# A change to a kernel

A Trainium2 kernel in raw Bass. Each change is traced through the code before it is run; then its result is given, and at the end why.

## The inputs

From the reference program:

~~~python
D_MODEL = 1024
BATCH = 1
SEQ = 256
DEPTH = 2
MEM_LEN = 256
MLA_HEADS = 8
MLA_NOPE_DIM = 64
MLA_ROPE_DIM = 32
MLA_V_DIM = 64
Q_LORA_RANK = 384
KV_LORA_RANK = 256
ROPE_THETA = 10000.0
DIL_HEADS = 8
DIL_HEAD_DIM = 64
DIL_PATTERNS = ((128, 1), (512, 4), (2048, 16))
N_BUCKETS = 32
MAX_DISTANCE = 2048
X_HEADS = 4
X_HEAD_DIM = D_MODEL // X_HEADS
D_FF = 4 * D_MODEL
Q_BLOCK = 128
EPS = 1e-6
MLA_WIDTH = MLA_HEADS * MLA_V_DIM
DIL_WIDTH = DIL_HEADS * DIL_HEAD_DIM
MIX_WIDTH = MLA_WIDTH + DIL_WIDTH
MLA_QK_DIM = MLA_NOPE_DIM + MLA_ROPE_DIM
IN_WIDTH = Q_LORA_RANK + KV_LORA_RANK + MLA_ROPE_DIM + 3 * DIL_WIDTH
DEPTH_2 = 1
D_MIX = D_MODEL
HEAD_DIM = 64
SG_WIDTH = D_MIX // 2
SG_GROUPS = SG_WIDTH // HEAD_DIM
SG_CHUNK = 128
NSA_WIDTH = D_MIX - SG_WIDTH
NSA_HEADS = NSA_WIDTH // HEAD_DIM
NSA_KV_HEADS = 2
NSA_GROUP = NSA_HEADS // NSA_KV_HEADS
KV_WIDTH = NSA_KV_HEADS * HEAD_DIM
N_BRANCH = 3
CMP_BLOCK = 32
CMP_STRIDE = 16
CMP_HIDDEN = 256
SLC_BLOCK = 64
def setup_inputs(seed=0):
    out = dict(first_inputs(seed))
    for name, value in second_inputs(seed + 1).items():
        if name != "x":
            out[name + "_2"] = value
    return out
def setup_inputs(seed=0):
    import zlib
    import numpy as np
    out = dict(_drawn_inputs(seed))
    spreads = {}
    factors = {'norm_mix_g_2': 2.695,
     'sg_ln_g_2': 8.0,
     'sg_ln_b_2': 8.0,
     'sg_b_2': 2.82,
     'q_norm_g_2': 8.0,
     'k_norm_g_2': 8.0,
     'cmp_b1_2': 8.0,
     'cmp_b2_2': 8.0,
     'mix_out_g_2': 3.217,
     'norm_mem_g_2': 8.0,
     'mem_kv_norm_g_2': 8.0,
     'mem_q_norm_g_2': 8.0,
     'mem_k_norm_g_2': 8.0,
     'norm_ffn_g_2': 7.173}
    for name, (base, spread) in spreads.items():
        noise = np.random.default_rng([zlib.crc32(name.encode()), seed]).standard_normal(out[name].shape)
        drawn = base * np.exp(spread * noise) if base else spread * noise
        out[name] = __import__('jax').numpy.asarray(drawn.astype(out[name].dtype))
    for name, factor in factors.items():
        out[name] = (out[name] * factor).astype(out[name].dtype)
    return out
~~~

## The kernel

This version passes the check below. Parts that the changes do not touch are left out, as marked.

~~~python
from contextlib import ExitStack
import numpy as np
import concourse.bass as bass
from concourse import mybir
F32 = mybir.dt.float32
F32R = mybir.dt.float32r
I32 = mybir.dt.int32
ALU = mybir.AluOpType
ACT = mybir.ActivationFunctionType
AX = mybir.AxisListType
P = 128
T = 256
TI = T // P
D = 1024
KD = D // P
EPS = 1e-6
DEPTH = 2
# ... lines 18 to 24 left out
HEADS = 8
# ... lines 26 to 33 left out
C_IDENT, C_SEL, C_BLOCK, C_CAUSAL = 0, 128, 256, 384
C_ONEHOT = 640
C_COL = 1152
C_CMP = 1160
C_PART = 1224
C_END = 1228
# ... lines 40 to 76 left out
N_MIX, N_MEM, N_KV, N_FFN, N_B1, N_MQ, N_MK, N_SGB, N_Q, N_K, N_B2, N_POS, N_ROWS = (
    0, 8, 16, 24, 32, 36, 37, 38, 46, 47, 50, 52, 84)
N_CMP = 15
# ... lines 80 to 91 left out
TE_ORDER = (
# ... lines 93 to 100 left out
    + [("slab", s) for s in range(20, 24)] + [("stat", 2), ("pair", 24), ("stat", 3), ("slab", 26),
     ("scores", 12), ("scores", 13), ("slab", 27), ("turn", 12), ("turn", 13), ("scores", 14), ("scores", 15),
     ("pv", 12), ("pv", 13), ("turn", 14), ("turn", 15),
     ("half", 28), ("pv", 14), ("pv", 15), ("half", 29), ("rest", 28), ("rest", 29), ("slab", 30), ("slab", 31),
     ("stat", 4), ("pair", 32), ("stat", 5)]
# ... lines 106 to 128 stand in the diff
    + [("out", 0)] + [("slab", s) for s in range(51, 55)] + [("out", 1)] + [("slab", s) for s in range(55, 59)]
# ... lines 130 to 157 left out
def bank_uses_2():
    uses = []
    for kind, n in TE_ORDER_2:
# ... lines 161 to 172 left out
        elif kind == "cpv":
# ... lines 174 to 181 stand in the diff
def o_bank_2(u):
    if u < 12:
# ... lines 184 to 190 stand in the diff
    "step", "y_evac", "cin", "cin_lo", "sgw_masked", "mem_inv", "hs_rstd", "hs_done", "ch_rows", "ch_evac", "ch_poly", "ch_g",
    "ch_lo", "kc_evac", "neg_rstd", "g_poly", "g_out", "ln_center", "ln_done", "vblk", "c_biased", "c_ready",
# ... lines 193 to 206 left out
    for first, name, signal, done in ((12, "xk", "xkv_evac", 1), (16, "xv", "xkv_evac", 5), (20, "mix", "a_evac", 1),
                                      (24, "xq", "z_evac", 17), (28, "xo", "a_evac", 5)):
# ... lines 209 to 216 left out
    for kind, n in TE_ORDER:
        if kind in ("slab", "half"):
# ... lines 219 to 252 left out
def build(nc, A, out):
    ctx = ExitStack()
    with ctx:
        def sem(name):
            return ctx.enter_context(nc.semaphore(name))
        def sb(name, shape, dt=F32, on=ctx):
            return on.enter_context(nc.sbuf_tensor(name, shape, dt))
# ... lines 260 to 267 left out
        cst = sb("cst", [P, C_END])
        toep = sb("toep", [P, HEADS, T])
        rope = sb("rope", [P, T])
# ... lines 271 to 279 left out
        root = sb("root", [P, 2 * T + 64])
# ... lines 281 to 283 left out
        row_inv = sb("row_inv", [P, 48])
        small = sb("small", [P, 16])
# ... lines 286 to 289 left out
        with early:
            q_t = sb("q_t", [P, HEADS, T], on=early)
            k_t = sb("k_t", [P, HEADS, T], on=early)
            v_mla = sb("v_mla", [P, TI, 512], on=early)
            v_dil = sb("v_dil", [P, TI, 512], on=early)
# ... lines 295 to 297 left out
            kx_t = sb("kx_t", [P, KD, T], on=early)
            vx = sb("vx", [P, TI, D], on=early)
            head_sq = sb("head_sq", [P, 2, 512], on=early)
# ... lines 301 to 305 left out
        sig = {name: sem(name) for name in PER}
# ... lines 307 to 321 left out
        once = {name: sem("b2_" + name) for name in ONCE}
        def value(name, layer, n):
            return layer * PER[name] + (n + (PER[name] if name in CREDIT else 0))
        ident = cst[:, C_IDENT:C_IDENT + P]
        sel = cst[:, C_SEL:C_SEL + P]
        ones = sb("ones", [P, P])
        causal = cst[:, C_CAUSAL:C_CAUSAL + T]
        eps = cst[:, C_COL + 4:C_COL + 5]
        def twice(ap):
            return ap.unsqueeze(1).broadcast_to([ap.shape[0], 2, T])
        def halves(bank):
            return bank.rearrange("p (a t) -> p a t", a=2)
# ... lines 334 to 416 left out
        def split_hi(act, layer, s):
            loads = s // RAW + 1 + (second(layer) and s >= 3)
            act.wait_ge(raw_loaded[s % RAW], layer * (16 * 32) + 16 * loads)
            if 64 * layer + s >= RING:
                act.wait_ge(sig["slab_used"], value("slab_used", layer, s - RING + 1))
            pieces = split_views_2 if second(layer) else split_views
            views = pieces(s if s < 64 else 0, w_hi[:, slot(layer, s)], raw[:, s % RAW])
            for n, (d, r) in enumerate(views):
                ins = act.activation(d, r, ACT.Copy)
            ins.then_inc(sig["slab_hi"], 1)
        def split_lo(dve, layer, s):
            dve.wait_ge(sig["slab_hi"], value("slab_hi", layer, s + 1))
            sp = s if s < 64 else 0
            pieces = split_views_2 if second(layer) else split_views
            for (d, r), (h, _) in zip(pieces(sp, w_lo[:, slot(layer, s)], raw[:, s % RAW]),
                                      pieces(sp, w_hi[:, slot(layer, s)], raw[:, s % RAW])):
                ins = dve.tensor_tensor(d, r, h.bitcast(F32), ALU.subtract)
            ins.then_inc(sig["slab_lo"], 1)
# ... lines 435 to 441 left out
        def bank(use, layer=0):
            return banks[(INDEX_2 if second(layer) else INDEX)[use] % N_BANKS]
# ... lines 444 to 543 left out
        def v2(name, n):
            return value(name, DEPTH, n)
# ... lines 546 to 552 left out
        ch_x, ch_y, ch_z = rope[:, 0:120], rope_q[:, 0:120], rope_k[:, 0:120]
        ln_rows = flat(toep)[:, 0:1024].rearrange("p (b n) -> p b n", b=2)
# ... lines 555 to 559 left out
        gates = rope[:, 128:176].rearrange("p (i h b) -> p i h b", i=TI, b=3)
        coef = rope[:, 176:224].rearrange("p (b i h) -> p b i h", b=3, i=TI)
        c_max, c_sum = rope_q[:, 128:144], rope_q[:, 144:160]
        ln_stat, mem_stat = rope_q[:, 176:182], rope_q[:, 182:186]
        ab_stat, neg_rstd = rope_q[:, 186:190], rope_q[:, 190:192]
        c_p = flat(qk_dil)[:, 0:512].rearrange("p (v a) -> p v a", v=2)
        c_pt = flat(qk_dil)[:, 512:1024].rearrange("p (v i t) -> p v i t", v=2, i=TI)
        c_z = flat(qk_dil)[:, 1024:1280].rearrange("p (v a) -> p v a", v=2)
# ... lines 568 to 573 stand in the diff
        block = ctx.enter_context(nc.Block())
        @block.sync
        def _(sp):
            for name in CREDIT:
                sp.sem_inc(sig[name], PER[name])
            sp.dma_start(ident, A["shape_constants"][:, C_IDENT:C_IDENT + P]).then_inc(i_load["ident"], 16)
            sp.dma_start(q_t[:, :, :].rearrange("p a b -> p (a b)").rearrange("p (i n) -> p i n", i=TI),
                         A["x"][0].rearrange("(i p) n -> p i n", p=P)).then_inc(i_load["x"], 16)
            sp.dma_start(k_t[:, :, :].rearrange("p a b -> p (a b)").rearrange("p (i n) -> p i n", i=TI),
                         A["mem"][0].rearrange("(i p) n -> p i n", p=P)).then_inc(i_load["mem"], 16)
# ... lines 584 to 681 left out
        def _(act):
# ... lines 683 to 732 left out
            def load_table(func):
                act.activation(small[:, 12:13], eps, func)
# ... lines 735 to 756 left out
            def causal_exps(layer, u):
                i, heads, kt = (unit_2 if second(layer) else unit)(u % 6)
                exps(layer, u, len(heads), P * kt, 16 * (u // 6) + 8 * i + heads[0], step=heads.step)
# ... lines 760 to 766 left out
            def turned_out(layer, u):
                act.wait_ge(sig["p_turned"], value("p_turned", layer, u + 1))
                if u >= PT_RING:
                    act.wait_ge(sig["pv"], value("pv", layer, u - PT_RING + 1))
                act.activation(p_t[:, u % PT_RING, :], bank(f"turn{u}", layer)[:, :], ACT.Copy)\
                    .then_inc(sig["pt_a"], 1)
# ... lines 773 to 915 left out
                split_hi(act, layer, 66)
# ... lines 917 to 927 stand in the diff
                act.wait_ge(once["ch_poly"], kind + 1)
                act.activation(ch_y[:, c], ch_z[:, c], ACT.Tanh, scale=GELU_B).then_inc(once["ch_tanh"], 1)
                act.wait_ge(once["ch_g"], kind + 1)
                act.activation(ch_hi[:, c], ch_z[:, c], ACT.Copy, scale=0.5).then_inc(once["ch_hi"], 1)
            def gelu_in(b):
                dst = (v_dil if b < 2 else vx)[:, :, 256 * (b % 2):256 * (b % 2) + 256]
                act.wait_ge(sig["slab_used"], v2("slab_used", 12 + b))
# ... lines 935 to 942 left out
            def gelu_tanh(b):
                act.wait_ge(once["g_poly"], b + 1)
                act.activation(gelu_part[b % 2], gelu_part[b % 2], ACT.Tanh, scale=GELU_B)\
                    .then_inc(once["g_tanh"], 1)
            def ab_squares(n):
                if n:
                    act.wait_ge(once["ab_var"], n)
                src = (a_tok if n < 2 else b_tok)[:, n % 2]
                act.activation(flat(rstd_c), src, ACT.Square, accum_out=ab_stat[:, n:n + 1])\
                    .then_inc(once["ab_var"], 1)
            def ab_root(n):
                act.wait_ge(once["ab_var"], 2 * n + 2)
                c = slice(2 * n, 2 * n + 2)
                act.activation(ab_stat[:, c], ab_stat[:, c], ACT.Sqrt, scale=1.0 / 512, bias=eps)\
                    .then_inc(once["ab_root"], 1)
            eps_64, eps_128, eps_4 = (cst[:, C_COL + c:C_COL + c + 1] for c in (5, 6, 7))
# ... lines 959 to 967 left out
            act.activation(mem_stat[:, 0:2], mem_stat[:, 0:2], ACT.Sqrt, scale=1.0 / D, bias=eps)\
                .then_inc(once["mem_root"], 1)
# ... lines 970 to 1021 stand in the diff
                    .then_inc(once["ln_var"], 1)
# ... lines 1023 to 1068 stand in the diff
                def ready(k):
# ... lines 1070 to 1077 left out
            root_of(DEPTH, 1, "stat1", T)
# ... lines 1079 to 1086 stand in the diff
            for u in (13, 15):
                turned_out(DEPTH, u)
# ... lines 1089 to 1108 left out
        def _(dve):
# ... lines 1110 to 1164 left out
            def bias_and_max(layer, u):
# ... lines 1166 to 1181 left out
            def turned_out(layer, u):
                dve.wait_ge(sig["p_turned"], value("p_turned", layer, u + 1))
                if u >= PT_RING:
                    dve.wait_ge(sig["pv"], value("pv", layer, u - PT_RING + 1))
                dve.tensor_copy(p_t[:, u % PT_RING, :], bank(f"turn{u}", layer)[:, :]).then_inc(sig["pt_v"], 1)
# ... lines 1187 to 1427 left out
            def then_next(ins):
# ... lines 1429 to 1439 stand in the diff
                        rr = rr.rearrange("p (a t) -> p a t", a=dst.shape[1])
                    ins = dve.scalar_tensor_tensor(dst, src, g_2[:, gain:gain + 1], rr, ALU.mult, ALU.mult)
                ins.then_inc(once["hs_done"], 1)
            def key_value(n):
                dve.wait_ge(sig["slab_used"], v2("slab_used", n + 2))
                b = bank(f"y{n + 1}", DEPTH)
                dve.tensor_tensor(k_t[:, n, :], b[:, 0:T], rstd[:, 0:T], ALU.mult)
                dve.tensor_tensor(v_mla[:, :, P * n:P * n + P], b[:, T:2 * T].rearrange("p (i c) -> p i c", i=TI),
                                  rstd[:, T:T + TI].unsqueeze(2).broadcast_to([P, TI, P]), ALU.mult)\
                    .then_inc(once["y_evac"], 1)
            def queries(n):
                dve.wait_ge(sig["slab_used"], v2("slab_used", n + 4))
                dve.tensor_tensor(q_t[:, 2 * n:2 * n + 2, :], halves(bank(f"y{n + 3}", DEPTH)[:, :]),
                                  twice(rstd[:, 0:T]), ALU.mult).then_inc(once["y_evac"], 1)
# ... lines 1454 to 1460 stand in the diff
                dve.tensor_tensor(x.rearrange("p (a n) -> p a n", a=2),
                                  bank(f"cht{kind}", DEPTH)[:, 0:60].rearrange("p (a n) -> p a n", a=2),
                                  g_2[:, N_B1 + 2 * kind:N_B1 + 2 * kind + 2].unsqueeze(2).broadcast_to([P, 2, 30]),
                                  ALU.add).then_inc(once["ch_evac"], 1)
                dve.wait_ge(once["ch_evac"], kind + 1)
# ... lines 1466 to 1471 stand in the diff
                dve.scalar_tensor_tensor(ch_lo[:, c], z, 0.5, ch_hi[:, c].bitcast(F32), ALU.mult, ALU.subtract)\
                    .then_inc(once["ch_lo"], 1)
            def gelu_poly(b):
                part = gelu_part[b % 2]
                x = (v_dil if b < 2 else vx)[:, :, 256 * (b % 2):256 * (b % 2) + 256]
                dve.wait_ge(once["g_square"], b + 1)
                then_next(dve.tensor_scalar(part, part, GELU_A, 1.0, ALU.mult, ALU.add))
                dve.tensor_tensor(part, part, x, ALU.mult).then_inc(once["g_poly"], 1)
            def gelu_out(b):
                x = (v_dil if b < 2 else vx)[:, :, 256 * (b % 2):256 * (b % 2) + 256]
                dve.wait_ge(once["g_tanh"], b + 1)
                dve.scalar_tensor_tensor(x, gelu_part[b % 2], 1.0, x, ALU.add, ALU.mult).then_inc(once["g_out"], 1)
            def per_head(ap):
                return ap.rearrange("p (h d) -> p h d", h=HEADS)
            def branch(i, o, weights, first):
                dst = b_tok[:, i] if first else o_tok[:, i, :]
                return dve.tensor_tensor(per_head(dst), per_head(o), weights.unsqueeze(2).broadcast_to([P, HEADS, 64]),
                                         ALU.mult)
            def attention_out(b):
# ... lines 1491 to 1501 left out
            def update(b, after, n, done, count):
                pair = x_t[:, 2 * b:2 * b + 2, :]
# ... lines 1504 to 1523 left out
            ins.then_inc(once["y_evac"], 1)
            dve.wait_ge(once["y_evac"], 1)
# ... lines 1526 to 1533 left out
            split_lo(dve, DEPTH, 4)
# ... lines 1535 to 1540 stand in the diff
            dve.tensor_tensor(cin_lo, cin, cin_hi.bitcast(F32), ALU.subtract).then_inc(once["cin_lo"], 1)
# ... lines 1542 to 1564 stand in the diff
                .then_inc(once["kc_evac"], 1)
            for v in range(2):
# ... lines 1567 to 1621 stand in the diff
                dve.tensor_tensor(c_p[:, v].rearrange("p (i j n) -> p i j n", i=TI, j=4),
                                  bank(f"cscores{v}", DEPTH)[:, 0:256].rearrange("p (i j n) -> p i j n", i=TI, j=4),
                                  cst[:, C_CMP:C_CMP + 64].rearrange("p (i n) -> p i n", i=TI).unsqueeze(2)
                                  .broadcast_to([P, TI, 4, 32]), ALU.add).then_inc(once["c_biased"], 1)
                dve.wait_ge(once["c_biased"], v + 1)
                then_next(dve.tensor_reduce(m, p3, AX.X, ALU.max, negate=True))
# ... lines 1628 to 1642 stand in the diff
            then_next(dve.tensor_scalar(c_sum, c_sum, 0.5, None, ALU.max))
            then_next(dve.reciprocal(c_sum, c_sum))
            for i in range(TI):
                ins = dve.tensor_tensor(coef[:, 0, i].rearrange("p (v j) -> p v j", v=2),
# ... lines 1647 to 1658 stand in the diff
                                  g_2[:, N_SGB:N_SGB + 8].unsqueeze(2).broadcast_to([P, 8, 64]), ALU.add)\
                    .then_inc(once["sgu_evac"], 1)
# ... lines 1661 to 1685 stand in the diff
                dve.wait_ge(once["ab_root"], n + 1)
                then_next(dve.reciprocal(ab_stat[:, c], ab_stat[:, c]))
                src = a_tok if n == 0 else b_tok
                for i in range(TI):
                    dve.scalar_tensor_tensor(src[:, i], src[:, i], ab_stat[:, 2 * n + i:2 * n + i + 1], out_gain[:, n],
# ... lines 1691 to 1701 stand in the diff
                update(b, "w", 0, "slab_used", 20 + b)
# ... lines 1703 to 1707 left out
            for n in range(2):
                dve.wait_ge(sig["slab_used"], v2("slab_used", 24 + n))
# ... lines 1710 to 1717 stand in the diff
                dve.tensor_reduce(neg_max[:, c:c + 2], halves(bank(f"scores{u}", DEPTH)[:, :]), AX.X, ALU.max,
# ... lines 1719 to 1746 left out
        def _(pe):
# ... lines 1748 to 1788 left out
            def stat(layer, n):
# ... lines 1790 to 1830 left out
            def scores(layer, u):
# ... lines 1832 to 1866 left out
            def pv(layer, u):
# ... lines 1868 to 1894 left out
            def slab(layer, s):
# ... lines 1896 to 1972 left out
            def pair(layer, s):
# ... lines 1974 to 1989 left out
            def stat_2(n):
# ... lines 1991 to 1994 left out
                    sum_tokens(DEPTH, b, n, False)
# ... lines 1996 to 2004 stand in the diff
                for m in range(2):
                    ins = pe.transpose(b[:, 30 * m:30 * m + 30], ch_rows[:, kind, P * m:P * m + P], ident[0:30, 0:30])
                ins.then_inc(once["ch_turned"], 1)
            def turn_token_weights(n):
# ... lines 2009 to 2012 left out
                ins.then_inc(once["sgw_turned"], 1)
            def turn_memory(n):
# ... lines 2015 to 2113 left out
            def slab_2(s):
# ... lines 2115 to 2178 left out
                elif s < 43:
                    wait = None
                    if s == 15:
                        def wait(k):
                            pe.wait_ge(sig["act_lo"], v2("act_lo", 8 + k + 1))
                    b = open_bank(pe, DEPTH, names[0])
                    if s == 19:
                        pe.wait_ge(sig["o_lo"], v2("o_lo", 4))
                    columns_slab(pe, DEPTH, s, b, *(o_parts if 19 <= s < 23 else act_parts), ready=wait)
                else:
                    n, c = divmod(s - 43, 4)
                    b = open_bank(pe, DEPTH, names[0]) if c == 0 else bank(f"down{n}", DEPTH)
                    if n == 0:
                        pe.wait_ge(sig["h_lo"], v2("h_lo", 4 * c + 4))
                    down_slab(DEPTH, s, b, c)
# ... lines 2194 to 2200 stand in the diff
            for kind, n in TE_ORDER_2:
# ... lines 2202 to 2220 left out
~~~

## The check

Each version is built for the chip and then run in the instruction-level simulator with its race detector on. The run must end, and the outputs must be finite and agree with the reference within bounds. A version can fail by a data race, a semaphore race, a deadlock, NaN or inf, wrong values, a read of memory that it has not written, or a refusal by the build. The simulator fills memory that was never written with NaN and refuses most reads of bytes that still belong to an earlier tile.

## Change 1, to the kernel above

~~~diff
--- before.py
+++ after.py
@@ -106,23 +106,20 @@
     + [("slab", s) for s in range(34, 64)] + [("stat", 6)])
 WARM = {("pair", 0): ("z0", 4), ("pair", 24): ("xq0", 3),
         ("pair", 32): ("up0", 3), }
-WARM_2 = {("pair", 0): ("y0", 4), ("hs", 1): ("hs1", 2), ("cht", 0): ("cht0", 3), ("slab", 9): ("gates", 10), ("slab", 10): ("kc", 4),
-          ("hs", 3): ("hs3", 3), ("slab", 11): ("g0", 2), ("pv", 1): ("g2", 3), ("scores", 8): ("scores8", 6),
-          ("mem", 2): ("mem2", 2), ("ot", 2): ("ot2", 10), ("slab", 19): ("w0", 2), ("hs", 6): ("hs6", 6),
-          ("scores", 12): ("scores12", 14), ("slab", 25): ("mo0", 2)}
+WARM_2 = {("pair", 0): ("y0", 4), ("ot", 2): ("ot2", 2), ("slab", 19): ("w0", 2), ("hs", 6): ("hs6", 6), ("hb", 6): ("hs6", 2),
+          ("scores", 12): ("scores12", 4), ("slab", 25): ("mo0", 2)}
 TE_ORDER_2 = (
-    [("pair", 0), ("stat", 0), ("slab", 2), ("slab", 3), ("slab", 4), ("hs", 0), ("sgw", 0), ("sgw", 1),
-     ("slab", 5), ("slab", 6), ("hs", 1), ("hs", 2), ("slab", 7), ("cht", 0), ("slab", 8), ("slab", 9), ("cht", 1),
-     ("slab", 10), ("hs", 3)]
-    + [("scores", u) for u in range(4)] + [("slab", 11), ("slab", 12), ("turn", 0), ("scores", 4), ("turn", 1),
-     ("pv", 0), ("scores", 5), ("turn", 2), ("pv", 1), ("slab", 13), ("turn", 3), ("pv", 2), ("turn", 4), ("pv", 3),
-     ("slab", 14), ("turn", 5), ("pv", 4), ("pv", 5)]
-    + [("vturn", 0), ("cscores", 0), ("cscores", 1)] + [("mem", b) for b in range(4)]
-    + [("scores", u) for u in range(6, 10)] + [("slab", 15), ("sgu", 0), ("sgu", 1), ("slab", 16), ("hs", 4), ("hs", 5),
-     ("cturn", 0), ("cpv", 0), ("cpv", 1), ("turn", 6), ("scores", 10), ("turn", 7), ("pv", 6), ("scores", 11),
-     ("turn", 8), ("pv", 7), ("slab", 17), ("turn", 9), ("pv", 8), ("turn", 10), ("pv", 9), ("turn", 11), ("pv", 10),
-     ("pv", 11), ("slab", 18)] + [("ot", b) for b in range(4)]
-    + [("slab", s) for s in range(19, 23)] + [("pair", 23), ("stat", 1), ("hs", 6), ("hs", 7)]
+    [("pair", 0), ("stat", 0), ("slab", 2), ("slab", 3), ("slab", 4), ("hs", 0), ("hs", 1), ("sgw", 0), ("sgw", 1),
+     ("slab", 5), ("hb", 0), ("hb", 1), ("hs", 2), ("slab", 6), ("hb", 2), ("cht", 0), ("slab", 7),
+     ("scores", 0), ("scores", 1), ("slab", 8), ("scores", 2), ("cht", 1), ("scores", 3), ("slab", 9), ("turn", 0), ("turn", 1),
+     ("slab", 10), ("scores", 4), ("pv", 0), ("scores", 5), ("pv", 1), ("turn", 2), ("turn", 3), ("slab", 11),
+     ("pv", 2), ("pv", 3), ("turn", 4), ("turn", 5), ("hs", 3), ("slab", 12), ("pv", 4), ("pv", 5), ("scores", 6),
+     ("scores", 7), ("vturn", 0), ("cscores", 0), ("slab", 13), ("cscores", 1), ("scores", 8), ("scores", 9), ("turn", 6)]
+    + [("mem", b) for b in range(4)] + [("slab", 14), ("scores", 10), ("turn", 7), ("pv", 6), ("pv", 7), ("cturn", 0),
+     ("slab", 15), ("cpv", 0), ("cpv", 1), ("scores", 11), ("turn", 8), ("turn", 9), ("slab", 16), ("hs", 4), ("pv", 8),
+     ("pv", 9), ("turn", 10), ("turn", 11), ("sgu", 0), ("sgu", 1), ("hb", 4), ("hs", 5), ("slab", 17), ("pv", 10),
+     ("pv", 11), ("hb", 5), ("slab", 18)] + [("ot", b) for b in range(4)]
+    + [("slab", s) for s in range(19, 23)] + [("pair", 23), ("stat", 1), ("hs", 6), ("hs", 7), ("hb", 6), ("hb", 7)]
     + [("scores", u) for u in range(12, 16)] + [("turn", 12), ("turn", 13), ("pv", 12), ("turn", 14), ("pv", 13),
      ("turn", 15), ("pv", 14), ("pv", 15)]
     + [("slab", 25), ("slab", 26), ("pair", 27), ("stat", 2)] + [("slab", s) for s in range(29, 51)]
@@ -174,8 +171,10 @@
             uses.append((f"oc{n}", "b_part", n + 1))
         elif kind == "mem":
             uses.append((f"mem{n}", "act_lo", 10 + 2 * n))
+        elif kind == "hb":
+            pass
         else:
-            signal = {"stat": "root", "sgw": "sgw_evac", "hs": "hs_root", "vturn": "vblk", "cht": "ch_evac",
+            signal = {"stat": "root", "sgw": "sgw_evac", "hs": "hs_done", "vturn": "vblk", "cht": "ch_evac",
                       "cscores": "c_biased", "sgu": "sgu_evac", "cturn": "cturn_evac", "ot": "o_lo", "out": "out_evac"}[kind]
             uses.append((f"{kind}{n}", signal, n + 1))
     return uses
@@ -184,7 +183,7 @@
         return o_bank(u)
     return 4 + (u - 12) // 2, u % 2 == 0, u % 2 == 1
 ONCE = [
-    "hs_mm", "ch_turned", "sgw_turned", "mem_turned", "vturned", "c_scores", "c_turned", "c_pv", "sgu_mm", "out_turned",
+    "hs_mm", "hs_spread", "ch_turned", "sgw_turned", "mem_turned", "vturned", "c_scores", "c_turned", "c_pv", "sgu_mm", "out_turned",
     "mem_scaled", "b_sum",
     "cin_hi", "mem_sum", "mem_root", "hs_square", "hs_root", "sgw_evac", "ch_tanh", "ch_hi", "gate_exp", "g_evac",
     "g_square", "g_tanh", "ln_var", "ln_root", "c_exp", "mv_evac", "ab_var", "ab_root", "out_evac",
@@ -568,6 +567,7 @@
         c_v = flat(qk_dil)[:, 1280:1792].rearrange("p (v a) -> p v a", v=2)
         kc = flat(qk_dil)[:, 1792:1856].rearrange("p (v n) -> p v n", v=2)
         kc_raw = flat(qk_dil)[:, 1856:1886]
+        head_inv = (small[:, 0:8], row_inv[:, 40:48])
         out_rows = flat(qk_dil).rearrange("p (b i n) -> p b i n", b=4, i=TI)
         prologue_x = flat(q_t).rearrange("p (i n) -> p i n", i=TI)
         prologue_mem = flat(k_t).rearrange("p (i n) -> p i n", i=TI)
@@ -917,11 +917,14 @@
             def head_square(n, src, dst, ready, count):
                 act.wait_ge(once[ready], count)
                 if n >= 2:
-                    act.wait_ge(once["hs_done"], n - 1)
+                    act.wait_ge(once["hs_mm"], n - 1)
                 act.activation(dst(head_sq[:, n % 2, :]), src, ACT.Square).then_inc(once["hs_square"], 1)
             def head_root(n, width, scale, bias):
                 act.wait_ge(once["hs_mm"], n + 1)
-                act.activation(head_sq[:, n % 2, 0:width], bank(f"hs{n}", DEPTH)[:, 0:width], ACT.Sqrt,
+                if n in (2, 4, 5, 6, 7):
+                    act.wait_ge(once["hs_spread"], {2: 1, 4: 3, 5: 2, 6: 4, 7: 5}[n])
+                dst = head_sq[:, n % 2, 0:width] if n == 3 else head_inv[n % 2][:, 0:width]
+                act.activation(dst, bank(f"hs{n}", DEPTH)[:, 0:width], ACT.Sqrt,
                                scale=scale, bias=bias).then_inc(once["hs_root"], 1)
             def hidden_tanh(kind):
                 c = slice(60 * kind, 60 * kind + 60)
@@ -970,52 +973,62 @@
             act.wait_ge(once["cin"], 1)
             act.activation(cin_hi, cin, ACT.Copy).then_inc(once["cin_hi"], 1)
             head_square(0, k_t[:, 0:2, :], halves, "y_evac", 3)
+            head_square(1, q_t[:, 0:2, :], halves, "y_evac", 4)
             split_hi(act, DEPTH, 6)
-            head_root(0, 512, 1.0 / 64, eps)
-            split_hi(act, DEPTH, 7)
-            head_square(1, q_t[:, 0:2, :], halves, "y_evac", 4)
+            head_root(0, 8, 1.0 / 64, eps)
+            head_root(1, 8, 1.0, eps_64)
             head_square(2, q_t[:, 2:4, :], halves, "y_evac", 5)
             for n in range(2):
                 act.wait_ge(once["sgw_turned"], n + 1)
                 act.activation(sg_w[:, 4 * n:4 * n + 4], bank(f"sgw{n}", DEPTH)[:, :].rearrange(
                     "p (g t) -> p g t", g=4), ACT.Copy).then_inc(once["sgw_evac"], 1)
+            split_hi(act, DEPTH, 7)
+            head_root(2, 8, 1.0, eps_64)
+            load_table(ACT.Exp)
             split_hi(act, DEPTH, 8)
-            head_root(1, 512, 1.0, eps_64)
-            head_root(2, 512, 1.0, eps_64)
             split_hi(act, DEPTH, 9)
             hidden_tanh(0)
             split_hi(act, DEPTH, 10)
-            split_hi(act, DEPTH, 11)
-            hidden_tanh(1)
-            split_hi(act, DEPTH, 12)
-            head_square(3, kc_raw, lambda b: b[:, 0:30], "kc_evac", 1)
-            head_root(3, 30, 1.0 / 64, eps)
             causal_exps(DEPTH, 0)
             causal_exps(DEPTH, 1)
+            split_hi(act, DEPTH, 11)
+            causal_exps(DEPTH, 2)
+            hidden_tanh(1)
+            causal_exps(DEPTH, 3)
             act.wait_ge(sig["slab_used"], v2("slab_used", 10))
             act.wait_ge(once["neg_rstd"], 1)
             for i in range(TI):
                 ins = act.activation(gates[:, i], bank("gates", DEPTH)[:, 24 * i:24 * i + 24].rearrange(
                     "p (h b) -> p h b", b=3), ACT.Exp, scale=neg_rstd[:, i:i + 1])
             ins.then_inc(once["gate_exp"], 1)
+            turned_out(DEPTH, 1)
+            split_hi(act, DEPTH, 12)
+            causal_exps(DEPTH, 4)
             split_hi(act, DEPTH, 13)
-            causal_exps(DEPTH, 2)
-            causal_exps(DEPTH, 3)
+            turned_out(DEPTH, 3)
+            causal_exps(DEPTH, 5)
+            head_square(3, kc_raw, lambda b: b[:, 0:30], "kc_evac", 1)
+            gelu_in(0)
+            turned_out(DEPTH, 5)
+            gelu_tanh(0)
             split_hi(act, DEPTH, 14)
-            gelu_in(0)
-            causal_exps(DEPTH, 4)
-            turned_out(DEPTH, 1)
+            head_root(3, 30, 1.0 / 64, eps)
+            load_table(ACT.Exp)
+            gelu_in(1)
             split_hi(act, DEPTH, 15)
-            gelu_in(1)
-            causal_exps(DEPTH, 5)
-            gelu_tanh(0)
-            turned_out(DEPTH, 3)
             gelu_tanh(1)
+            causal_exps(DEPTH, 6)
+            causal_exps(DEPTH, 7)
+            def compressed_exp(v):
+                act.wait_ge(once["c_ready"], v + 1)
+                act.activation(c_p[:, v], c_p[:, v], ACT.Exp).then_inc(once["c_exp"], 1)
+            compressed_exp(0)
+            gelu_in(2)
             split_hi(act, DEPTH, 16)
-            turned_out(DEPTH, 5)
-            gelu_in(2)
-            split_hi(act, DEPTH, 17)
-            gelu_in(3)
+            gelu_tanh(2)
+            compressed_exp(1)
+            causal_exps(DEPTH, 8)
+            causal_exps(DEPTH, 9)
             act.wait_ge(once["ln_center"], 1)
             for i in range(TI):
                 act.activation(head_sq[:, i, :], v_dil[:, i, :], ACT.Square, accum_out=ln_stat[:, 2 + i:3 + i])\
@@ -1023,46 +1036,50 @@
             act.wait_ge(once["ln_var"], TI)
             act.activation(ln_stat[:, 2:4], ln_stat[:, 2:4], ACT.Sqrt, scale=1.0 / 512, bias=eps_4)\
                 .then_inc(once["ln_root"], 1)
-            gelu_tanh(2)
-            gelu_tanh(3)
-            for v in range(2):
-                act.wait_ge(once["c_ready"], v + 1)
-                act.activation(c_p[:, v], c_p[:, v], ACT.Exp).then_inc(once["c_exp"], 1)
+            load_table(ACT.Exp)
             act.wait_ge(sig["slab_used"], v2("slab_used", 15))
             for k in range(8):
                 act.wait_ge(once["mem_turned"], k // 2 + 1)
                 act.activation(act_hi[:, k], bank(f"mem{k // 2}", DEPTH)[:, T * (k % 2):T * (k % 2) + T], ACT.Copy,
                                scale=g_2[:, N_KV + k:N_KV + k + 1]).then_inc(sig["act_hi"], 1)
-            causal_exps(DEPTH, 6)
-            causal_exps(DEPTH, 7)
+            turned_out(DEPTH, 7)
+            gelu_in(3)
+            act.wait_ge(once["c_turned"], 1)
+            act.activation(c_pt.rearrange("p v i t -> p (v i t)"), bank("cturn0", DEPTH)[:, :], ACT.Copy)\
+                .then_inc(once["cturn_evac"], 1)
+            split_hi(act, DEPTH, 17)
+            causal_exps(DEPTH, 10)
+            gelu_tanh(3)
+            def memory_keys(n):
+                act.wait_ge(sig["slab_used"], v2("slab_used", 16 + n))
+                act.activation(kx_t[:, 2 * n:2 * n + 2, :], halves(bank(f"mk{n}", DEPTH)[:, :]), ACT.Copy)\
+                    .then_inc(once["mk_evac"], 1)
+                head_square(4 + n, kx_t[:, 2 * n:2 * n + 2, :], halves, "mk_evac", n + 1)
+            memory_keys(0)
             split_hi(act, DEPTH, 18)
-            causal_exps(DEPTH, 8)
-            causal_exps(DEPTH, 9)
-            head_square(4, kx_t[:, 0:2, :], halves, "mk_evac", 1)
-            head_square(5, kx_t[:, 2:4, :], halves, "mk_evac", 2)
+            turned_out(DEPTH, 9)
+            causal_exps(DEPTH, 11)
+            load_table(ACT.Sqrt)
+            memory_keys(1)
+            head_root(4, 4, 1.0 / P, eps)
             split_hi(act, DEPTH, 19)
-            head_root(4, 512, 1.0 / P, eps)
-            head_root(5, 512, 1.0 / P, eps)
-            turned_out(DEPTH, 7)
-            causal_exps(DEPTH, 10)
-            causal_exps(DEPTH, 11)
-            turned_out(DEPTH, 9)
-            split_hi(act, DEPTH, 20)
+            turned_out(DEPTH, 11)
+            act.wait_ge(once["sgu_out"], TI)
+            ab_squares(0)
+            ab_squares(1)
+            ab_root(0)
+            head_root(5, 4, 1.0 / P, eps)
             for n in range(2):
                 act.wait_ge(sig["slab_used"], v2("slab_used", 18 + n))
                 act.activation(mem_v[:, :, T * n:T * n + T], halves(bank(f"mv{n}", DEPTH)[:, :]), ACT.Copy)\
                     .then_inc(once["mv_evac"], 1)
                 if n == 0:
-                    turned_out(DEPTH, 11)
-                    act.wait_ge(once["sgu_out"], TI)
-                    ab_squares(0)
-                    ab_squares(1)
-                    ab_root(0)
+                    split_hi(act, DEPTH, 20)
+                    for i in range(TI):
+                        act.wait_ge(once["b_sum"], TI + i + 1)
+                        ab_squares(2 + i)
+                    ab_root(1)
             split_hi(act, DEPTH, 21)
-            for n in range(TI):
-                act.wait_ge(once["b_sum"], TI + n + 1)
-                ab_squares(2 + n)
-            ab_root(1)
             for b in range(4):
                 o_part(DEPTH, b, 4 * (b // 2), b % 2)
             def updated(after, splits):
@@ -1079,8 +1096,8 @@
             split_hi(act, DEPTH, 26)
             head_square(6, q_t[:, 0:2, :], halves, "mq_evac", 1)
             head_square(7, q_t[:, 2:4, :], halves, "mq_evac", 2)
-            head_root(6, 512, 1.0, eps_128)
-            head_root(7, 512, 1.0, eps_128)
+            head_root(6, 4, 1.0, eps_128)
+            head_root(7, 4, 1.0, eps_128)
             split_hi(act, DEPTH, 27)
             for u in range(12, 16):
                 exps(DEPTH, u, 2, T, 32 + 2 * (u - 12), halves(bank(f"scores{u}", DEPTH)[:, :]))
@@ -1429,11 +1446,18 @@
                 chain[0] += 1
                 ins.then_inc(once["step"], 1)
                 dve.wait_ge(once["step"], chain[0])
-            def head_norms(n, targets, width):
-                r = head_sq[:, n % 2, 0:width]
+            def head_inverse(n):
+                w = {False: 4, True: 8}[n < 4]
+                r = head_sq[:, n % 2, 0:30] if n == 3 else head_inv[n % 2][:, 0:w]
                 dve.wait_ge(once["hs_root"], n + 1)
                 dve.reciprocal(r, r).then_inc(once["hs_rstd"], 1)
-                dve.wait_ge(once["hs_rstd"], n + 1)
+            def head_norms(n, targets):
+                if n == 3:
+                    r = head_sq[:, n % 2, 0:30]
+                    dve.wait_ge(once["hs_rstd"], n + 1)
+                else:
+                    r = bank(f"hs{n}", DEPTH)
+                    dve.wait_ge(once["hs_spread"], n + 1 - (n > 3))
                 for dst, src, gain, a, b in targets:
                     rr = r[:, a:b]
                     if len(dst.shape) == 3:
@@ -1454,7 +1478,7 @@
             def hidden_rows(kind):
                 dve.wait_ge(sig["slab_used"], v2("slab_used", 7 + 2 * kind))
                 dve.tensor_copy(ch_rows[:, kind], bank(f"ch{kind}", DEPTH)[0:30, 0:256]).then_inc(once["ch_rows"], 1)
-            def hidden(kind):
+            def hidden_poly(kind):
                 c = slice(60 * kind, 60 * kind + 60)
                 x, y, z = ch_x[:, c], ch_y[:, c], ch_z[:, c]
                 dve.wait_ge(once["ch_turned"], kind + 1)
@@ -1466,6 +1490,9 @@
                 then_next(dve.tensor_tensor(y, x, x, ALU.mult))
                 then_next(dve.tensor_scalar(y, y, GELU_A, 1.0, ALU.mult, ALU.add))
                 dve.tensor_tensor(z, y, x, ALU.mult).then_inc(once["ch_poly"], 1)
+            def hidden_out(kind):
+                c = slice(60 * kind, 60 * kind + 60)
+                x, y, z = ch_x[:, c], ch_y[:, c], ch_z[:, c]
                 dve.wait_ge(once["ch_tanh"], kind + 1)
                 dve.scalar_tensor_tensor(z, y, 1.0, x, ALU.add, ALU.mult).then_inc(once["ch_g"], 1)
                 dve.wait_ge(once["ch_hi"], kind + 1)
@@ -1535,6 +1562,7 @@
             key_value(0)
             key_value(1)
             split_lo(dve, DEPTH, 5)
+            queries(0)
             dve.wait_ge(once["mem_root"], 1)
             dve.reciprocal(mem_stat[:, 2:4], mem_stat[:, 0:2]).then_inc(once["mem_inv"], 1)
             dve.wait_ge(once["cin_hi"], 1)
@@ -1542,23 +1570,39 @@
             dve.wait_ge(once["sgw_loaded"], 16)
             dve.scalar_tensor_tensor(sg_w, causal[:, P:T].unsqueeze(1).broadcast_to([P, 8, P]), -1.0, sg_w,
                                      ALU.is_ge, ALU.mult).then_inc(once["sgw_masked"], 1)
+            split_lo(dve, DEPTH, 6)
+            queries(1)
+            head_inverse(0)
+            head_inverse(1)
             then_next(dve.memset(flat(qk_dil)[:, 1024:1856], 0.0))
-            split_lo(dve, DEPTH, 6)
-            queries(0)
-            head_norms(0, [(k_t[:, n, :], k_t[:, n, :], N_K + 1 + n, T * n, T * n + T) for n in range(2)], 512)
+            head_norms(0, [(k_t[:, n, :], k_t[:, n, :], N_K + 1 + n, T * n, T * n + T) for n in range(2)])
             split_lo(dve, DEPTH, 7)
-            queries(1)
+            head_norms(1, [(q_t[:, 0:2, :], q_t[:, 0:2, :], N_Q, 0, 512)])
+            head_inverse(2)
+            hidden_rows(0)
+            head_norms(2, [(q_t[:, 2:4, :], q_t[:, 2:4, :], N_Q, 0, 512)])
+            hidden_poly(0)
             split_lo(dve, DEPTH, 8)
-            hidden_rows(0)
-            for n in range(2):
-                head_norms(1 + n, [(q_t[:, 2 * n:2 * n + 2, :], q_t[:, 2 * n:2 * n + 2, :], N_Q, 0, 512)], 512)
+            hidden_out(0)
             split_lo(dve, DEPTH, 9)
-            hidden(0)
+            bias_and_max(DEPTH, 0)
+            bias_and_max(DEPTH, 1)
+            split_lo(dve, DEPTH, 10)
             hidden_rows(1)
-            split_lo(dve, DEPTH, 10)
+            bias_and_max(DEPTH, 2)
+            hidden_poly(1)
+            bias_and_max(DEPTH, 3)
+            hidden_out(1)
             split_lo(dve, DEPTH, 11)
-            hidden(1)
+            turned_out(DEPTH, 0)
+            flat_gates = rope[:, 128:176]
+            dve.wait_ge(once["gate_exp"], 1)
+            then_next(dve.tensor_scalar(flat_gates, flat_gates, 1.0, None, ALU.add))
+            then_next(dve.reciprocal(flat_gates, flat_gates))
+            bias_and_max(DEPTH, 4)
             split_lo(dve, DEPTH, 12)
+            bias_and_max(DEPTH, 5)
+            turned_out(DEPTH, 2)
             dve.wait_ge(sig["slab_used"], v2("slab_used", 11))
             kcb = bank("kc", DEPTH)
             dve.tensor_scalar(kc_raw, kcb[:, 0:30], g_2[:, N_B2:N_B2 + 1], None, ALU.add)\
@@ -1567,55 +1611,28 @@
                 dve.tensor_scalar(c_z[:, v].rearrange("p (a n) -> p a n", a=4)[:, :, 0:N_CMP],
                                   kcb[:, 64 + N_CMP * v:64 + N_CMP * v + N_CMP].unsqueeze(1).broadcast_to([P, 4, N_CMP]),
                                   g_2[:, N_B2 + 1:N_B2 + 2], None, ALU.add).then_inc(once["kc_evac"], 1)
-            head_norms(3, [(kc[:, :, 0:N_CMP], kc_raw.rearrange("p (v n) -> p v n", v=2), N_K, 0, 30)], 30)
-            for u in range(4):
-                bias_and_max(DEPTH, u)
+            attention_out(0)
             split_lo(dve, DEPTH, 13)
-            flat_gates = rope[:, 128:176]
-            dve.wait_ge(once["gate_exp"], 1)
-            then_next(dve.tensor_scalar(flat_gates, flat_gates, 1.0, None, ALU.add))
-            then_next(dve.reciprocal(flat_gates, flat_gates))
-            turned_out(DEPTH, 0)
-            split_lo(dve, DEPTH, 14)
-            bias_and_max(DEPTH, 4)
-            gelu_poly(0)
-            bias_and_max(DEPTH, 5)
-            turned_out(DEPTH, 2)
-            split_lo(dve, DEPTH, 15)
-            gelu_poly(1)
-            attention_out(0)
-            turned_out(DEPTH, 4)
-            gelu_out(0)
-            gelu_out(1)
-            split_lo(dve, DEPTH, 16)
             dve.wait_ge(once["ch_lo"], 2)
             back_inverse(DEPTH - 1, 2)
-            dve.wait_ge(once["g_out"], 2)
-            then_next(dve.tensor_reduce(ln_stat[:, 0:2], v_dil[:, :, :], AX.X, ALU.add))
-            then_next(dve.tensor_scalar(ln_stat[:, 0:2], ln_stat[:, 0:2], -1.0 / 512, None, ALU.mult))
-            dve.tensor_tensor(v_dil[:, :, :], v_dil[:, :, :], ln_stat[:, 0:2].unsqueeze(2).broadcast_to([P, TI, 512]),
-                              ALU.add).then_inc(once["ln_center"], 1)
+            gelu_poly(0)
+            turned_out(DEPTH, 4)
+            split_lo(dve, DEPTH, 14)
+            gelu_out(0)
+            head_inverse(3)
+            head_norms(3, [(kc[:, :, 0:N_CMP], kc_raw.rearrange("p (v n) -> p v n", v=2), N_K, 0, 30)])
+            gelu_poly(1)
             attention_out(1)
-            gelu_poly(2)
-            split_lo(dve, DEPTH, 17)
-            gelu_poly(3)
-            dve.wait_ge(once["ln_root"], 1)
-            then_next(dve.reciprocal(ln_stat[:, 4:6], ln_stat[:, 2:4]))
-            dve.wait_ge(once["ln_loaded"], 32)
-            for i in range(TI):
-                then_next(dve.scalar_tensor_tensor(v_dil[:, i, :], v_dil[:, i, :], ln_stat[:, 4 + i:5 + i],
-                                                   ln_rows[:, 0], ALU.mult, ALU.mult))
-            dve.tensor_tensor(v_dil[:, :, :], v_dil[:, :, :], ln_rows[:, 1].unsqueeze(1).broadcast_to([P, TI, 512]),
-                              ALU.add).then_inc(once["ln_done"], 1)
-            gelu_out(2)
-            gelu_out(3)
+            bias_and_max(DEPTH, 6)
+            bias_and_max(DEPTH, 7)
+            gelu_out(1)
             dve.wait_ge(once["vturned"], 1)
             for v in range(2):
                 ins = dve.tensor_tensor(c_v[:, v].rearrange("p (a d) -> p a d", a=4),
                                         bank("vturn0", DEPTH)[:, P * v:P * v + 64].unsqueeze(1).broadcast_to([P, 4, 64]),
                                         cst[:, C_PART:C_PART + 4].unsqueeze(2).broadcast_to([P, 4, 64]), ALU.mult)
             ins.then_inc(once["vblk"], 1)
-            for v in range(2):
+            def compressed_softmax(v):
                 p3 = c_p[:, v].rearrange("p (a n) -> p a n", n=32)
                 m = c_max[:, 8 * v:8 * v + 8]
                 dve.wait_ge(once["c_scores"], v + 1)
@@ -1628,15 +1645,34 @@
                 then_next(dve.tensor_scalar(m, m, 1.0e25, None, ALU.min))
                 dve.tensor_tensor(p3, p3, m.unsqueeze(2).broadcast_to([P, 8, 32]), ALU.add)\
                     .then_inc(once["c_ready"], 1)
+            compressed_softmax(0)
+            split_lo(dve, DEPTH, 15)
+            dve.wait_ge(once["g_out"], 2)
+            then_next(dve.tensor_reduce(ln_stat[:, 0:2], v_dil[:, :, :], AX.X, ALU.add))
+            then_next(dve.tensor_scalar(ln_stat[:, 0:2], ln_stat[:, 0:2], -1.0 / 512, None, ALU.mult))
+            dve.tensor_tensor(v_dil[:, :, :], v_dil[:, :, :], ln_stat[:, 0:2].unsqueeze(2).broadcast_to([P, TI, 512]),
+                              ALU.add).then_inc(once["ln_center"], 1)
+            gelu_poly(2)
+            compressed_softmax(1)
+            bias_and_max(DEPTH, 8)
+            bias_and_max(DEPTH, 9)
+            turned_out(DEPTH, 6)
+            gelu_out(2)
+            split_lo(dve, DEPTH, 16)
+            dve.wait_ge(once["ln_root"], 1)
+            then_next(dve.reciprocal(ln_stat[:, 4:6], ln_stat[:, 2:4]))
+            dve.wait_ge(once["ln_loaded"], 32)
+            for i in range(TI):
+                then_next(dve.scalar_tensor_tensor(v_dil[:, i, :], v_dil[:, i, :], ln_stat[:, 4 + i:5 + i],
+                                                   ln_rows[:, 0], ALU.mult, ALU.mult))
+            dve.tensor_tensor(v_dil[:, :, :], v_dil[:, :, :], ln_rows[:, 1].unsqueeze(1).broadcast_to([P, TI, 512]),
+                              ALU.add).then_inc(once["ln_done"], 1)
             for k in range(8):
                 dve.wait_ge(sig["act_hi"], v2("act_hi", 10 + k - k % 2))
                 dve.scalar_tensor_tensor(act_lo[:, k], bank(f"mem{k // 2}", DEPTH)[:, T * (k % 2):T * (k % 2) + T],
                                          g_2[:, N_KV + k:N_KV + k + 1], act_hi[:, k].bitcast(F32),
                                          ALU.mult, ALU.subtract).then_inc(sig["act_lo"], 1)
-            bias_and_max(DEPTH, 6)
-            bias_and_max(DEPTH, 7)
-            bias_and_max(DEPTH, 8)
-            bias_and_max(DEPTH, 9)
+            bias_and_max(DEPTH, 10)
             dve.wait_ge(once["c_exp"], 2)
             then_next(dve.tensor_reduce(c_sum, flat(qk_dil)[:, 0:512].rearrange("p (a n) -> p a n", n=32),
                                         AX.X, ALU.add))
@@ -1647,12 +1683,18 @@
                                         gates[:, i, :, 0].rearrange("p (v j) -> p v j", v=2),
                                         c_sum.rearrange("p (v i j) -> p v i j", v=2, i=TI)[:, :, i], ALU.mult)
             then_next(ins)
+            gelu_poly(3)
+            split_lo(dve, DEPTH, 17)
+            gelu_out(3)
+            for i in range(TI):
+                dve.wait_ge(once["c_pv"], i + 1)
+                branch(i, bank(f"oc{i}", DEPTH)[:, :], coef[:, 0, i], False).then_inc(once["b_part"], 1)
+            bias_and_max(DEPTH, 11)
+            turned_out(DEPTH, 8)
+            attention_out(2)
             split_lo(dve, DEPTH, 18)
-            def memory_keys(n):
-                dve.wait_ge(sig["slab_used"], v2("slab_used", 16 + n))
-                dve.tensor_copy(kx_t[:, 2 * n:2 * n + 2, :], halves(bank(f"mk{n}", DEPTH)[:, :]))\
-                    .then_inc(once["mk_evac"], 1)
-            memory_keys(0)
+            turned_out(DEPTH, 10)
+            head_inverse(4)
             for i in range(TI):
                 dve.wait_ge(once["sgu_mm"], i + 1)
                 dve.tensor_tensor(per_head(a_tok[:, i]), per_head(bank(f"sgu{i}", DEPTH)[:, :]),
@@ -1661,25 +1703,11 @@
                 dve.wait_ge(once["sgu_evac"], i + 1)
                 dve.scalar_tensor_tensor(a_tok[:, i], vx[:, i, 0:512], 0.5, a_tok[:, i], ALU.mult, ALU.mult)\
                     .then_inc(once["sgu_out"], 1)
-            memory_keys(1)
-            dve.wait_ge(once["c_turned"], 1)
-            dve.tensor_copy(c_pt.rearrange("p v i t -> p (v i t)"), bank("cturn0", DEPTH)[:, :])\
-                .then_inc(once["cturn_evac"], 1)
-            for i in range(TI):
-                dve.wait_ge(once["c_pv"], i + 1)
-                branch(i, bank(f"oc{i}", DEPTH)[:, :], coef[:, 0, i], False).then_inc(once["b_part"], 1)
-            turned_out(DEPTH, 6)
-            bias_and_max(DEPTH, 10)
-            bias_and_max(DEPTH, 11)
-            turned_out(DEPTH, 8)
-            split_lo(dve, DEPTH, 19)
-            attention_out(2)
             def memory_key_norms(n):
                 pair = kx_t[:, 2 * n:2 * n + 2, :]
-                head_norms(4 + n, [(pair, pair, N_MK, 0, 512)], 512)
+                head_norms(4 + n, [(pair, pair, N_MK, 0, 512)])
             memory_key_norms(0)
-            turned_out(DEPTH, 10)
-            split_lo(dve, DEPTH, 20)
+            split_lo(dve, DEPTH, 19)
             attention_out(3)
             def over_norms(n):
                 c = slice(2 * n, 2 * n + 2)
@@ -1691,11 +1719,13 @@
                                              ALU.mult, ALU.mult).then_inc(once["ab_scaled"], 1)
             dve.wait_ge(once["out_gain_loaded"], 16)
             over_norms(0)
+            head_inverse(5)
+            split_lo(dve, DEPTH, 20)
+            over_norms(1)
+            memory_key_norms(1)
             split_lo(dve, DEPTH, 21)
-            over_norms(1)
             for b in range(4):
                 o_rest(DEPTH, b, 4 * (b // 2), b % 2)
-            memory_key_norms(1)
             for b in range(4):
                 if b < 3:
                     split_lo(dve, DEPTH, 22 + b)
@@ -1710,8 +1740,10 @@
                 dve.tensor_tensor(q_t[:, 2 * n:2 * n + 2, :], halves(bank(f"mq{n}", DEPTH)[:, :]),
                                   twice(rstd[:, 0:T]), ALU.mult).then_inc(once["mq_evac"], 1)
             for n in range(2):
+                head_inverse(6 + n)
+            for n in range(2):
                 pair = q_t[:, 2 * n:2 * n + 2, :]
-                head_norms(6 + n, [(pair, pair, N_MQ, 0, 512)], 512)
+                head_norms(6 + n, [(pair, pair, N_MQ, 0, 512)])
             for u in range(12, 16):
                 dve.wait_ge(sig["scores"], v2("scores", u + 1))
                 c = 32 + 2 * (u - 12)
@@ -1996,9 +2028,23 @@
             def head_sums(n):
                 b = open_bank(pe, DEPTH, f"hs{n}")
                 pe.wait_ge(once["hs_square"], n + 1)
-                w = 30 if n == 3 else 512
-                over = cst[:, C_BLOCK:C_BLOCK + P] if n < 4 else ones[:, :]
-                pe.matmul(b[:, 0:w], over, head_sq[:, n % 2, 0:w], start=True, stop=True).then_inc(once["hs_mm"], 1)
+                if n == 3:
+                    pe.matmul(b[:, 0:30], cst[:, C_BLOCK:C_BLOCK + P], head_sq[:, n % 2, 0:30], start=True, stop=True)\
+                        .then_inc(once["hs_mm"], 1)
+                    return
+                over = cst[:, C_BLOCK:C_BLOCK + P:64] if n < 4 else ones[:, 0:1]
+                w = over.shape[1]
+                for j in range(4):
+                    ins = pe.matmul(b[:, w * j:w * j + w], head_sq[:, n % 2, P * j:P * j + P], over, start=True, stop=True)
+                ins.then_inc(once["hs_mm"], 1)
+            def head_spread(n):
+                b = bank(f"hs{n}", DEPTH)
+                pe.wait_ge(once["hs_rstd"], n + 1)
+                w = 2 if n < 4 else 1
+                for j in range(4):
+                    per_token = head_inv[n % 2][:, w * j:w * j + w].unsqueeze(2).broadcast_to([P, w, P // w])
+                    ins = pe.matmul(b[:, P * j:P * j + P], per_token, ident, start=True, stop=True)
+                ins.then_inc(once["hs_spread"], 1)
             def turn_hidden(kind):
                 b = open_bank(pe, DEPTH, f"cht{kind}")
                 pe.wait_ge(once["ch_rows"], kind + 1)
@@ -2194,7 +2240,7 @@
             def pair_2(s):
                 names = [slab_banks_2(s + n)[0][0] for n in range(2)]
                 slab_pair(pe, DEPTH, s, names, {0: 0, 23: 16, 27: 24}[s])
-            steps_2 = {"slab": slab_2, "pair": pair_2, "stat": stat_2, "hs": head_sums, "sgw": turn_token_weights, "cht": turn_hidden, "mem": turn_memory,
+            steps_2 = {"slab": slab_2, "pair": pair_2, "stat": stat_2, "hs": head_sums, "hb": head_spread, "sgw": turn_token_weights, "cht": turn_hidden, "mem": turn_memory,
                        "vturn": turn_compressed_values, "cscores": compressed_scores, "cturn": turn_compressed,
                        "cpv": compressed_pv, "sgu": spatial, "scores": scores_2, "pv": pv_2, "ot": turn_o_2,
                        "turn": lambda u: turn(DEPTH, u), "out": turn_out}
~~~

### Trace

1. Hunks in diff order.
- `WARM_2` drops most entries, changes counts, and adds `("hb", 6): ("hs6", 2)`.
- `TE_ORDER_2` is reordered and gains `hb` 0, 1, 2, 4, 5, 6, 7.
- `bank_uses_2` gives `hb` no bank use, and the `hs` banks are released by `hs_done` instead of `hs_root`.
- `ONCE` gains `hs_spread`.
- `head_inv` is `small[:, 0:8]` and `row_inv[:, 40:48]`.
- ACT: `head_square` waits on `hs_mm`, `head_root` writes `head_inv`, and the stream is reordered. `mk_evac` and `cturn_evac` move to ACT, with table loads added.
- DVE: `head_norms` is split into `head_inverse` and `head_norms`, the latter reading PSUM. `hidden` is split and the stream is reordered.
- PE: `head_sums` produces per-token columns, `head_spread` is new, and `steps_2` gains `hb`.

2. Arithmetic of the new sums. For n < 4, `over` is `cst[:, C_BLOCK:C_BLOCK + P:64]`, two columns, so w = 2. For j = 0..3 the stationary operand is `head_sq[:, n % 2, P*j:P*j+P]` (128 by 128), and the output is `b[:, 2j:2j+2]`, 8 columns after j = 3. This matches `head_root(0, 8, ...)`. For n ≥ 4, w = 1 gives 4 columns, matching width 4. The spread computes `out[m, t] = per_token[t, m]`: with w = 2, m 0..63 takes column 2j and m 64..127 takes 2j+1. Columns P*j..P*j+P reach 512. The shapes and the mapping agree.

3. PSUM flags. Each small matmul starts and stops its own group on disjoint columns. A later start clears bits and not data, as the Trainium skill's PSUM page says, and no group accumulates afterwards. Eight columns survive. The fp32 outputs fit one 2 KiB bank, and `scalar_tensor_tensor` takes only one PSUM input.

4. Can `head_inv` be overwritten early? Spread counts are 0→1, 1→2, 2→3, 4→4, 5→5, 6→6, 7→7. The root waits are 2:1, 4:3, 5:2, 6:4, 7:5, each the completion of the spread that last read that half. `head_norms` waits for `n + 1 - (n > 3)`: for n = 4 that is 4, for n = 7 it is 7. The late `divided` calls use columns 32 + 2*(u-12), so 32..39 of `row_inv`, and `load_table` writes `small[:, 12:13]`. No printed line overlaps.

5. Is `head_sq` safe under the weaker wait? Square 2 waits for `hs_mm` 1, the last reader of half 0. Square 3 waits for 2, square 7 for 6. Half 1 also carries n = 3's root until `head_norms(3)`. The ln squares write both halves only after `ln_center`, issued on DVE after `head_norms(3)`, and square 5 comes later on ACT. That use holds.

6. Could the streams deadlock early? `y_evac` reaches 3, 4, 5 through `key_value(1)`, `queries(0)`, `queries(1)`. DVE's `split_lo` 6 needs ACT's `split_hi` 6, which follows square 1, whose `y_evac` 4 comes from `queries(0)`, earlier on DVE. `hb 0` needs `head_inverse(0)`, after `queries(1)`, which needs slab 4, already issued. `hb 2` needs `head_inverse(2)`, before `head_norms(2)`. No cycle here.

7. Middle of the order. PE `hs 3` needs `head_square(3)`, after exps 5 and `kc_evac` 1; DVE makes `kc_evac` before `attention_out(0)`. `cscores 0` follows `head_inverse(3)`, which needs root 3, after `split_hi` 14. `gelu_tanh(0)` before that needs `gelu_poly(0)`, placed ahead of `split_lo` 14 on DVE. The mem banks need `act_lo`, whose ACT source waits for slab 14, and slab 14 precedes `cturn` on PE. No cycle appears, with RING, PT_RING and the o-bank rules left out.

8. Late part. `hb 4` needs `head_inverse(4)`, after `turned_out` 10; turn 10 precedes it on PE. `hb 5` needs `head_inverse(5)`, after `attention_out(3)`, for which pv 11 is issued before `hb 5`. `over_norms(0)` needs `ab_root(0)`, after `sgu_out`, made before. ACT then runs root 5. The moved `mk_evac` pair is produced and first waited for on ACT, and DVE reads `kx_t` only after the spread, so the data are ordered.

9. Who owns bank hs6 when the warm entry fires? `WARM_2` entries name a step and a bank with a count. The old entries, such as `("pv", 1): ("g2", 3)` and `("hs", 1): ("hs1", 2)`, name a bank whose real content is produced at or after that step. The new `("hb", 6): ("hs6", 2)` differs: `TE_ORDER_2` has `("hs", 6), ("hs", 7), ("hb", 6)`, so `head_sums(6)` has already written four live columns of sums into hs6.

10. Is anything ordering that warm work after ACT's read? ACT issues `head_square` 6, `head_square` 7, then `head_root(6, 4, ...)`, reading `bank("hs6")[:, 0:4]`. On PE, hs 7 waits for `hs_square` 8, which precedes root 6 on ACT. The first PE wait that implies root 6 is complete is `pe.wait_ge(once["hs_rstd"], n + 1)`, inside `head_spread`. Work emitted ahead of that step has passed no such wait. An `open_bank` on hs6 would test only the previous tenant of the bank, since `hb` is `pass` in `bank_uses_2`.

11. Consequence. Two filler matmuls into hs6 can run right after hs 7, while root 6 waits or reads. If they cover columns 0..3 the sums are destroyed; even in other columns, a PE write and an ACT read share the bank and quadrants, which the Trainium skill's PSUM page calls a collision. The warm loop itself is left out, so its columns and exact position cannot be read. The table's form indicates filler writes into the named bank before the step.

12. Weighing. Slot counts, spread counts and orders close. The one access without an ordering line is the filler into hs6 between `head_sums(6)` and ACT's `head_root(6)`. The detector would report that pair before any wrong value is compared, so the forecast is a data race on PSUM; wrong values come second. A hidden omitted line that orders the filler would turn this into a pass.

Verdict before the run: it fails with a data race (chance of passing: 35 in 100).

### Result

The version was refused by the build.

~~~text
AssertionError: matmul: the stationary operand (lhsT) lowers to [[16, 128], [1, 2], [0, 64]], which must be a [K, M] pattern with exactly one free dimension (got 3 dims including the partition dim); slice or rearrange lhsT so its free dims merge (the compiler back end: "RHS AP can only have one free dimension")
  line 2264, in kernel: build(nc, A, out)
  line 1778, in build: @block.tensor
  line 2252, in _: steps_2[kind](n)
  line 2046, in head_spread: ins = pe.matmul(b[:, P * j:P * j + P], per_token, ident, start=True, stop=True)
~~~

## Trying a fix

The refusal names the stationary operand of `head_spread`. `small` has 16 columns, so `[16, 128]` is the partition step and count; `[1, 2], [0, 64]` are the two head columns and their 64 repeats. Step 2 of the trace checked the mapping, but a step of 1 followed by a step of 0 cannot merge into one free dimension. The line of the change that builds `per_token` set this off. A repair must give the matmul 128 columns under one step. `head_inverse` can write its reciprocals, repeated, into `head_sq`, whose squares are spent once `hs_mm` arrives; this keeps full 128-row outputs. The next square in that half must then also wait for `hs_spread`. Separately, the filler at `hb` 6 (steps 9 to 11) likely hits live sums in `hs6`; naming `scores12`, the next bank opened, avoids that, as `("pv", 1)` named `g2`.

~~~diff
--- before.py
+++ after.py
@@ -107,5 +107,5 @@
 WARM = {("pair", 0): ("z0", 4), ("pair", 24): ("xq0", 3),
         ("pair", 32): ("up0", 3), }
-WARM_2 = {("pair", 0): ("y0", 4), ("ot", 2): ("ot2", 2), ("slab", 19): ("w0", 2), ("hs", 6): ("hs6", 6), ("hb", 6): ("hs6", 2),
+WARM_2 = {("pair", 0): ("y0", 4), ("ot", 2): ("ot2", 2), ("slab", 19): ("w0", 2), ("hs", 6): ("hs6", 6), ("hb", 6): ("scores12", 2),
           ("scores", 12): ("scores12", 4), ("slab", 25): ("mo0", 2)}
 TE_ORDER_2 = (
@@ -919,4 +919,5 @@
                 if n >= 2:
                     act.wait_ge(once["hs_mm"], n - 1)
+                    act.wait_ge(once["hs_spread"], n - 1 - (n > 4))
                 act.activation(dst(head_sq[:, n % 2, :]), src, ACT.Square).then_inc(once["hs_square"], 1)
             def head_root(n, width, scale, bias):
@@ -1449,7 +1450,11 @@
             def head_inverse(n):
                 w = {False: 4, True: 8}[n < 4]
-                r = head_sq[:, n % 2, 0:30] if n == 3 else head_inv[n % 2][:, 0:w]
+                if n == 3:
+                    r = d = head_sq[:, n % 2, 0:30]
+                else:
+                    r = head_inv[n % 2][:, 0:w].unsqueeze(2).broadcast_to([P, w, 512 // w])
+                    d = head_sq[:, n % 2, :].rearrange("p (a c) -> p a c", a=w)
                 dve.wait_ge(once["hs_root"], n + 1)
-                dve.reciprocal(r, r).then_inc(once["hs_rstd"], 1)
+                dve.reciprocal(d, r).then_inc(once["hs_rstd"], 1)
             def head_norms(n, targets):
                 if n == 3:
@@ -2041,7 +2046,6 @@
                 b = bank(f"hs{n}", DEPTH)
                 pe.wait_ge(once["hs_rstd"], n + 1)
-                w = 2 if n < 4 else 1
                 for j in range(4):
-                    per_token = head_inv[n % 2][:, w * j:w * j + w].unsqueeze(2).broadcast_to([P, w, P // w])
+                    per_token = head_sq[:, n % 2, P * j:P * j + P]
                     ins = pe.matmul(b[:, P * j:P * j + P], per_token, ident, start=True, stop=True)
                 ins.then_inc(once["hs_spread"], 1)
~~~

Each stationary operand becomes 128 adjacent columns, so the refusal goes. Columns 128j to 128j+127 hold two heads of 64 repeats, or one of 128. The added waits ask for spreads 1, 2, 3, 3, 4, 5 at squares 2 to 7, each issued on the tensor engine before the matching `hs`, so no new cycle appears through that `hs`. The risk lies in left-out aliases, bank rules and the reordered streams, which the build refusal kept from running; a pass is somewhat likelier than not. Chance of passing: 62 in 100.

The patched version passed the check.

The build accepts the new operand and the patched version passes in the simulator; it was not run on a chip. It cures the refusal. What it gives up is the narrow reciprocal, now over 512 columns instead of 8 or 4, and some freedom of order: from square 2 on, `head_square` waits for `hs_spread`, so the waits in `head_root` are redundant. A repair need not give the matmul 128 columns under one step, as the try puts it: by the message's rule, two matmuls of 64 stationary columns each, one per head, also have one free dimension; that form was not run. The `WARM_2` edit is a guess at the left-out filler code, untested alone.

## Why change 1 failed

The deciding rule is the message's own: a stationary operand has a partition dimension and one free dimension. Two free dimensions that both count more than 1 merge only if the outer step equals the inner step times its count, here 64 × 0 = 0, while the outer step is 1. With w = 1 one value is repeated 128 times, so n ≥ 4 would probably have been accepted. Before the change the stationary operands were plain slices of `cst` or `ones`, and `head_sq` streamed past them.

On a chip. The build refuses this version, so no program exists and nothing reaches a chip.

The trace in hindsight. Step 2 stopped short; the shapes and the mapping it gives hold. It checked that the w = 2 columns map to m 0..63 and 64..127 and closed with "The shapes and the mapping agree". It treated a correct shape as a legal operand and did not write the [step, count] list of `per_token`. The work of steps 3 to 8 could not decide the outcome, since emission stops at the first `hb`.

Steps 9 to 11 named a different, possible fault: filler for `("hb", 6)` written into hs6 with nothing ordering it against ACT's read in `head_root(6, 4, ...)`. No run tested that pairing, and the lines that emit the filler are left out. The patched version names `scores12` there, so its pass neither confirms nor refutes the race. Step 12 ranked this possible race first, although a build refusal comes before any simulation. Its last sentence is false: a left-out line that orders the filler could not turn this into a pass, since the build refuses the operand either way.

To carry over. When a change builds a matmul's stationary operand from a view with more than one free dimension, such as a broadcast, write out its [step, count] pairs and check that the free dimensions merge into one; a right shape and a right element mapping do not show this.
